# A change to a kernel

A Trainium2 kernel in raw Bass. Each change is traced through the code before it is run; then its result is given, and at the end why.

## The inputs

From the reference program:

~~~python
D_MODEL = 1024
BATCH = 1
SEQ = 512
DEPTH = 4
N_MIXERS = 3
D_FF = 4 * D_MODEL
Q_BLOCK = 128
ROPE_BASE = 10000.0
EPS = 1e-6
NEG_INF = -1e30
MLA_HEADS = 8
MLA_Q_RANK = 256
MLA_KV_RANK = 128
MLA_NOPE = 128
MLA_ROPE = 64
MLA_V = 128
SB_HEADS = 16
SB_HEAD_DIM = D_MODEL // SB_HEADS
RET_HEADS = 4
RET_KEY_DIM = D_MODEL // RET_HEADS
RET_VAL_DIM = 2 * D_MODEL // RET_HEADS
RET_CHUNK = 128
N_MLA_LAYERS = (DEPTH + 2) // 3
N_SB_LAYERS = (DEPTH + 1) // 3
N_RET_LAYERS = DEPTH // 3
DEPTH_2 = 1
HEAD_DIM = 64
ROPE_DIMS = HEAD_DIM // 4
ROPE_THETA = 500000.0
NORM_EPS = 1e-6
NEG_INF_2 = -1e30
NSA_HEADS = 8
NSA_KV_GROUPS = 2
NSA_Q_PER_KV = NSA_HEADS // NSA_KV_GROUPS
CMP_BLOCK = 32
CMP_STRIDE = 16
CMP_HIDDEN = 256
SLC_BLOCK = 64
SLC_TOPN = 16
FORCE_SCORE = 1e3
WIN = 512
NSA_QBLOCK = 64
DIL_PATTERNS = ((128, 1), (512, 4), (2048, 16))
DIL_GROUPS = len(DIL_PATTERNS)
DIL_HEADS_PER_GROUP = 4
DIL_WIDTH = DIL_HEADS_PER_GROUP * HEAD_DIM
DIL_BLOCK = 128
def setup_inputs(seed=0):
    out = dict(first_inputs(seed))
    for name, value in second_inputs(seed + 1).items():
        if name != "x":
            out[name + "_2"] = value
    return out
def setup_inputs(seed=0):
    import zlib
    import numpy as np
    out = dict(_drawn_inputs(seed))
    spreads = {}
    factors = {'mla_q_norm': 4.087,
     'ret_gn_g': 2.841,
     'norm1_g_2': 5.163,
     'nsa_q_norm_2': 8.0,
     'nsa_k_norm_2': 8.0,
     'cmp_pe_k_2': 8.0,
     'cmp_pe_v_2': 7.553,
     'dil_q_norm_2': 8.0,
     'dil_k_norm_2': 8.0,
     'norm2_g_2': 13.544}
    for name, (base, spread) in spreads.items():
        noise = np.random.default_rng([zlib.crc32(name.encode()), seed]).standard_normal(out[name].shape)
        drawn = base * np.exp(spread * noise) if base else spread * noise
        out[name] = __import__('jax').numpy.asarray(drawn.astype(out[name].dtype))
    for name, factor in factors.items():
        out[name] = (out[name] * factor).astype(out[name].dtype)
    return out
~~~

## The kernel

This version passes the check below. Parts that the changes do not touch are left out, as marked.

~~~python
from collections import Counter, namedtuple
from contextlib import ExitStack
import numpy as np
import concourse.bass as bass
from concourse import mybir
T = 512
D = 1024
P = 128
C = D // P
TB = T // P
FF = 4 * D
LAYERS = 4
# ... lines 13 to 21 left out
NSA_H, NSA_G, HD = 8, 2, 64
N_CMP = (T - 32) // 16 + 1
# ... lines 24 to 28 left out
BLOCK = 16
SPARSE = 128
# ... lines 31 to 53 left out
ARENA = 52
# ... lines 55 to 87 left out
def slots_of(stage):
    return {"mla": 4 + 1 + 1 + 3 + 8, "sb": 32, "ret": 64, "ffn": 64,
            "nsa": 20 + 4 + 8 + 1 + 4 + 1 + 16 + 6 + 8, "peer": 8 + 256}[stage[0]]
STICK = (((0, 3, 0), (0, 1, P)), ((1, 3, 0), (1, 1, P)), ((0, 2, 0), (1, 2, 2 * P)), ((0, 0, 0),), ((1, 0, 0),))
PAIR = len(STICK)
MERGE_ORDER = tuple(range(5, 16)) + tuple(range(5))
MERGE_EARLY = 10
# ... lines 95 to 100 stand in the diff
    ACT, ALU, AX = mybir.ActivationFunctionType, mybir.AluOpType, mybir.AxisListType
    n_slots = sum(slots_of(s) for s in stages)
    ctx = ExitStack()
    with ctx:
# ... lines 105 to 111 left out
        arena = rows[:, 0:ARENA, :]
        y = rows[:, ARENA:ARENA + C, :]
        rinv = rows[:, ARENA + C, :]
        tmp = rows[:, ARENA + C + 1, :]
# ... lines 116 to 126 left out
        gates = scalars[:, 11 * C:11 * C + TB * 24].rearrange("p (a n) -> p a n", a=TB)
        same = sb("same", [P, 8 * E2_PART], f16)
# ... lines 129 to 135 left out
        lat = sb("lat", [P, 6, TB])
        kv_root, q_root, kv_inv, q_inv, q_neg, row_bias = (lat[:, i, :] for i in range(6))
        ps = ctx.enter_context(nc.psum_tensor("ps", [P, 8, T], f32))
        ident, rot_mla, rot_nsa, window = (mat[:, i, :] for i in range(4))
# ... lines 140 to 145 left out
        arena16 = arena[:, :, :].bitcast(f16).rearrange("p c (a t) -> p c a t", a=2)
# ... lines 147 to 153 left out
        def v(name, i=0, n=1):
            return vec[:, VEC_AT[name] + i:VEC_AT[name] + i + n]
        def const(kind, name):
            at = PHASE_OFFSET.get(kind, 0)
            for k, w in PHASE_WIDTHS[kind].items():
                if k == name:
                    return pc[:, at:at + w]
                at += w
            raise KeyError(name)
# ... lines 163 to 223 left out
        s_score = sem("scores")
        s_masked = sem("masked")
        s_prob = sem("exponentials")
        s_normed = sem("probs")
        s_pt = sem("probs_transposed")
        s_ptc = sem("probs_copied")
        s_pv = sem("mixed_values")
        s_o = sem("head_out")
# ... lines 232 to 280 left out
        def mla_rows():
            rows = []
            for hd in range(MLA_H):
                half = slice(64 * (hd % 2), 64 * (hd % 2) + 64)
                for qb in range(TB):
                    q = slice(qb * P, qb * P + P)
                    n = (qb + 1) * P
                    products = [(arena[:, hd, q], arena[:, 12 + hd, 0:n]),
                                (arena[half, 8 + hd // 2, q], arena[half, 28, 0:n])]
                    values = [(P, arena[:, 20 + 2 * kb:22 + 2 * kb, :]
                               .rearrange("p a t -> p (a t)")[:, hd * P:hd * P + P]) for kb in range(qb + 1)]
                    mask = const("mla", "causal")[:, (TB - 1 - qb) * P:T]
                    rows.append(Row([Seg(products, n, mask, values)], None, None, hd, qb, True, True,
                                    arena16[:, hd] if qb == TB - 1 else None, 0, P))
            return rows
# ... lines 296 to 324 stand in the diff
                for qb in range(TB):
                    q = slice(qb * P, qb * P + P)
                    n = (qb + 1) * P
                    pair = []
                    for odd in range(2):
                        half = slice(64 * odd, 64 * odd + 64)
                        segs = []
# ... lines 332 to 340 left out
        cmp_k = arena[:, 48, 0:32]
        cmp_v = arena[:, 48, 64:192]
        cmp_h = arena[:, 48, 192:192 + 8 * 32].rearrange("p (a c) -> p a c", a=8)
        def nat(kb):
            return arena[:, 20 + 2 * kb:22 + 2 * kb, :].rearrange("p a t -> p (a t)")
# ... lines 346 to 390 left out
        def column(cols, k):
# ... lines 392 to 406 left out
                             [arena[:, 46, :], arena[:, 47, :], arena[:, 49, :]],
                             [arena[:, 50, :], arena[:, 51, :], arena[:, 6, :]]], 1, None)
        def probs(places, i):
            return places.probs[i % len(places.probs)]
# ... lines 411 to 417 stand in the diff
        def _(sp):
            def one(n, freed):
                if n >= RING:
                    sp.wait_ge(freed, n - RING + 1)
# ... lines 422 to 447 left out
            def late(c):
# ... lines 449 to 490 left out
        def _(pool):
            def weights_low(j, loops=0):
                pool.wait_ge(s_whigh, loops + (j + 1))
                nc.gpsimd.tensor_tensor(halves[:, j % RING, 1, :], ring[:, j % RING, :], halves[:, j % RING, 0, :],
                                        ALU.subtract).then_inc(s_wlow, 1)
# ... lines 496 to 511 left out
            for n, stage in enumerate(stages):
# ... lines 513 to 522 left out
                if stage[0] == "sb":
                    lows(done, end + 24 + AHEAD)
                    done = end + 24 + AHEAD
                    for n in range(SB_H // 2 * PAIR):
                        pool.wait_ge(s_logh, n + 1)
                        pair = stick_log16[:, PAIR * (n // PAIR % 2) + n % PAIR]
# ... lines 529 to 571 left out
        def _(pe):
# ... lines 573 to 601 left out
            def token_norms(place, inverse=mean_inv):
                seen["minv"] += 1
                pe.wait_ge(s_minv, seen["minv"])
                for tb in range(TB):
                    mm = nc.tensor.matmul(ps[:, place, tb * P:tb * P + P], inverse[:, tb:tb + 1].to_broadcast([P, P]),
                                          ident, start=True, stop=True)
# ... lines 608 to 688 left out
            def row_blocks(rows, places, late):
# ... lines 690 to 693 left out
                for i in range(len(rows) + lag + 2):
# ... lines 695 to 704 left out
                    if lag <= i < len(rows) + lag:
# ... lines 706 to 710 left out
                        for sg in r.segs:
# ... lines 712 to 714 left out
                            src = probs(places, i - lag)
# ... lines 716 to 721 left out
                    if i >= lag + 2:
# ... lines 723 to 729 left out
                        pt = turned(places, i - lag - 2)
                        todo = [(s, kb, nk, va) for s, sg in enumerate(r.segs) for kb, (nk, va) in enumerate(sg.values)]
# ... lines 732 to 824 left out
            def stick_breaking():
# ... lines 826 to 831 left out
                def logits(p, units, head=0):
# ... lines 833 to 836 left out
                    def score(u, c, kb, at):
                        half = slice(64 * c, 64 * c + 64)
# ... lines 839 to 861 left out
                def suffix(p, u):
                    pe.wait_ge(s_logl, PAIR * p + max(u, 2) + 1)
                    b = ps[:, (PAIR * p + u) % 6, :]
                    todo = [(suffix16, at, part) for c, kb, at in STICK[u] for part in logs(p, c, kb)]
# ... lines 866 to 871 left out
                def mixed(p):
                    pe.wait_ge(s_stick, PAIR * p + PAIR)
                    if p >= 2:
                        pe.wait_ge(s_o, p - 1 + seen["group"])
# ... lines 876 to 882 left out
                    mm.then_inc(s_pv, 1)
# ... lines 884 to 902 left out
                pe.wait_ge(s_o, seen["group"])
                linear([arena16[:, k] for k in range(C)], 8, after=output_norm)
            def retention():
                input_norm(h)
                for hd in range(RET_H):
# ... lines 908 to 911 left out
                    for kb in range(TB):
# ... lines 913 to 919 left out
                        mm.then_inc(s_score, 1)
# ... lines 921 to 924 left out
                    for m in range(4):
                        n = seen["rv"]
                        if n >= 2:
                            pe.wait_ge(s_o, seen["group"] - 1)
                        for kb in range(TB):
                            mm = nc.tensor.matmul(ps[:, 6 + n % 2, kb * P:T],
                                                  arena[:, 20 + kb, m * P:m * P + P],
                                                  arena[:, 28 + kb, 0:T - kb * P],
                                                  start=(kb == 0), stop=(kb == TB - 1), skip_group_check=True)
                        mm.then_inc(s_pv, 1)
                        seen["rv"] += 1
                        seen["group"] += 1
                    sum_squares([y[:, 4 + k, :] for k in range(4)])
                wait(s_gated, "gated", RET_H * 4)
                linear([arena16[:, k] for k in range(16)], 8, after=output_norm)
            def pair_rows(pairs, places, fill):
                lag, n = places.lag, len(pairs)
# ... lines 942 to 948 stand in the diff
                                if g >= 3:
                                    pe.wait_ge(s_masked, base_mask + g - 2)
                                a, b = sg.products[0]
                                nc.tensor.matmul(ps[:, g % 3, 0:sg.keys], a, b, start=True, stop=True)\
# ... lines 953 to 966 stand in the diff
                                src = probs(places, 2 * (i - lag) + c)
                                lo = T // 2 * c if shared else 0
                                for kb, (nk, _) in enumerate(row.segs[s].values):
                                    mm = nc.tensor.transpose(
                                        ps[0:nk, 3 + (g - base_pt) % 2, lo + kb * P:lo + kb * P + P],
                                        src[:, at + kb * P:at + kb * P + nk], ident)
                                if c or not shared:
                                    mm.then_inc(s_pt, 1)
                                    seen["pt"] += 1
                            at += pair[0].segs[s].keys
# ... lines 977 to 982 stand in the diff
                        seen["ptc"] += 1 if narrow(pair) else 2 * len(pair[0].segs)
                        pe.wait_ge(s_ptc, seen["ptc"])
                        todo = [(s, kb) for s, sg in enumerate(pair[0].segs) for kb in range(len(sg.values))]
                        for k, (s, kb) in enumerate(todo):
                            for c, row in enumerate(pair):
                                nk, va = row.segs[s].values[kb]
                                pt = turned(places, 2 * (i - lag - 1) + c)[s]
# ... lines 990 to 1000 stand in the diff
                first = seen["tile"]
                def stat(m):
                    if m in unit_rows:
                        u = unit_rows.index(m)
# ... lines 1005 to 1055 left out
                for kind in range(2):
                    for m in range(2):
                        linear(inputs, 1)
                        some_turns(1)
# ... lines 1060 to 1069 stand in the diff
                        some_turns(1)
                        linear(inputs, 1)
                linear(inputs, 1)
                w = ring[:, slot(), :]
                b = bank()
                pe.wait_ge(s_evac, compressed)
                for g in range(NSA_G):
                    for m in range(2):
                        mm = nc.tensor.matmul(b[64 * g:64 * g + 64, 0:N_CMP], w[:, 64 * m:64 * m + 64],
# ... lines 1079 to 1139 left out
            def experts():
# ... lines 1141 to 1149 left out
                for kind, m in head_order()[2:]:
                    if kind == "q":
                        linear([h16[:, k] for k in range(C)], m + 1, begun=m)
                    else:
                        pe.wait_ge(s_evac, t0 + head_tiles(("q", m)))
                        for c in range(2):
                            b = bank()
                            half = slice(64 * c, 64 * c + 64)
# ... lines 1158 to 1271 left out
        def _(act):
# ... lines 1273 to 1373 left out
            def row_blocks(rows, places):
                base_row, base_pv = seen["row"], seen["pv"]
                gi = 0
                lag = places.lag
                for i in range(len(rows) + lag + 3):
                    if i < len(rows):
                        r = rows[i]
                        keys = sum(sg.keys for sg in r.segs)
                        buf = probs(places, i)[:, 0:keys]
# ... lines 1383 to 1451 left out
            def ffn(with_ada):
# ... lines 1453 to 1455 left out
                with act.Fori(0, FF // P // 8) as i:
                    for j in range(8):
# ... lines 1458 to 1469 left out
                        nc.scalar.activation(hidden[:, bass.ds(i * 8 + j, 1), 0, :]
                                             .rearrange("p o t -> p (o t)"), relu, ACT.Copy).then_inc(s_hid, 1)
# ... lines 1472 to 1492 left out
            def stick_breaking():
# ... lines 1494 to 1500 left out
                def softplus(p, u):
                    n = PAIR * p + u
                    buf = stick_e[n % 4]
                    act.wait_ge(s_zc, n + 1)
                    nc.scalar.activation(buf, buf, ACT.Exp).then_inc(s_ac, 1)
                    seen["ac"] += 1
                    act.wait_ge(s_ac, seen["ac"])
                    nc.scalar.activation(buf, buf, ACT.Ln, bias=1.0).then_inc(s_sp, 1)
                def weights(p, u):
                    if u == 0 and p >= 2:
                        act.wait_ge(s_pv, seen["pv"] + p - 1)
# ... lines 1512 to 1514 left out
                for p in range(SB_H // 2 + 1):
# ... lines 1516 to 1525 left out
                    if p:
                        act.wait_ge(s_pv, seen["pv"] + p)
                        nc.scalar.activation(arena16[:, p - 1, 0], ps[:, 6 + (p - 1) % 2, :], ACT.Copy).then_inc(s_oh, 1)
# ... lines 1529 to 1533 left out
            def tokens_copy(dst, tb):
# ... lines 1535 to 1538 left out
                nc.scalar.activation(dst, ps[:, t % LIN_BANKS, :], ACT.Copy, scale=1.0 / W_SCALE).then_inc(s_evac, 1)
            def retention():
# ... lines 1541 to 1543 left out
                for hd in range(RET_H):
# ... lines 1545 to 1548 left out
                    if hd:
                        act.wait_ge(s_gated, 4 * hd)
                    for m in range(4):
                        weighted(arena[:, 24 + m, :], 1, func=ACT.Silu)
                    for m in range(4):
                        seen["pv"] += 1
                        act.wait_ge(s_pv, seen["pv"])
                        b = ps[:, 6 + m % 2, :]
                        square(y[:, 4 + m, :], b)
                        nc.scalar.activation(y[:, m, :], b, ACT.Copy).then_inc(s_o, 1)
                    rms(rinv, 2 * D // RET_H)
                seen["rot"] += 4 * RET_H
                output(2)
            def pair_rows(pairs, places, between):
                lag, n = places.lag, len(pairs)
# ... lines 1564 to 1570 stand in the diff
                            act.wait_ge(s_masked, seen["mask"] + 2 * len(row.segs) - 1 + c)
                            nc.scalar.activation(buf, buf, ACT.Exp, scale=-1.0, bias=small[:, at % 8:at % 8 + 1],
                                                 accum_out=small[:, 8 + at % 8:9 + at % 8]).then_inc(s_prob, 1)
                        seen["mask"] += 2 * len(pairs[i][0].segs)
                    if lag <= i < n + lag:
# ... lines 1576 to 1582 stand in the diff
                            nc.scalar.activation(
                                turned_pair(places, i - lag)[0:nk, :, 0:width],
# ... lines 1585 to 1591 stand in the diff
                                nk, width = row.segs[s].values[0][0], P * len(row.segs[s].values)
                                nc.scalar.activation(turned(places, 2 * (i - lag) + c)[s][0:nk, 0:width],
# ... lines 1594 to 1604 stand in the diff
                act.wait_ge(s_gains, 3)
                feed(seen["used"] + AHEAD)
                for m in range(20):
                    b = tile(1)
# ... lines 1609 to 1645 left out
                nc.scalar.activation(y[:, 7, 0:N_CMP], b[:, 0:N_CMP], ACT.Square, scale=1.0 / W_SCALE).then_inc(s_sq, 1)
# ... lines 1647 to 1682 left out
            def experts():
# ... lines 1684 to 1750 left out
                for f in range(FOLD):
                    half = slice(f * SPARSE, (f + 1) * SPARSE)
# ... lines 1753 to 1805 left out
        def _(dve):
            seen = Counter()
            def link(ins):
                seen["vd"] += 1
                ins.then_inc(s_vd, 1)
                dve.wait_ge(s_vd, seen["vd"])
# ... lines 1812 to 1814 left out
            def mul(out_, a, b):
                return nc.vector.tensor_tensor(out_, a, b, ALU.mult)
            def add(out_, a, b):
                return nc.vector.tensor_tensor(out_, a, b, ALU.add)
# ... lines 1819 to 2033 left out
            def angles(inv, parts=(0, 1)):
# ... lines 2035 to 2038 left out
                for i in parts:
# ... lines 2040 to 2044 left out
                    src = y[:, 0, :]
                    for part in TWO_PI:
                        link(nc.vector.scalar_tensor_tensor(out=r, in0=k, scalar=-part, in1=src, op0=ALU.mult,
                                                            op1=ALU.add))
                        src = r
# ... lines 2050 to 2056 left out
            def row_blocks(rows, places, between):
                base_row, base_pt = seen["row"], seen["pt"]
                done_pt = []
                gi = 0
                lag = places.lag
                for i in range(len(rows) + lag + 4):
                    if i < len(rows):
# ... lines 2064 to 2068 left out
                        buf = probs(places, i)
# ... lines 2070 to 2086 left out
                    if 1 <= i < len(rows) + 1:
                        r = rows[i - 1]
                        keys = sum(sg.keys for sg in r.segs)
                        buf = probs(places, i - 1)[:, 0:keys]
                        total = small[:, 4 + (i - 1) % 4:5 + (i - 1) % 4]
                        inv = small[:, 8 + (i - 1) % 4:9 + (i - 1) % 4]
# ... lines 2093 to 2100 left out
            def mla():
                first = seen["mla"] == 0
                for k, name in enumerate(("q_norm", "q_norm", "kv_norm")):
                    own = latent_gains[k]
# ... lines 2105 to 2153 left out
            def ffn(with_ada):
# ... lines 2155 to 2171 left out
                if with_ada:
                    for n in range(ADA_PIECES):
# ... lines 2174 to 2176 left out
                        nc.vector.tensor_tensor(ada_low[:, piece], ada_sum[:, piece], ada_high[:, piece],
                                                ALU.subtract).then_inc(s_adal, 1)
# ... lines 2179 to 2191 left out
            def ada_groups(m):
                for g in (2 * m - 2, 2 * m - 1):
                    seen["adag"] += 1
                    dve.wait_ge(s_adag, seen["adag"])
                    own = tmp.rearrange("p (a n) -> p a n", n=P)
                    diagonal = ident.rearrange("p (a n) -> p a n", a=1).to_broadcast([P, TB, P])
                    mul(own, ps[:, 6 + g % 2, :].rearrange("p (a n) -> p a n", n=P), diagonal).then_inc(s_adax, 1)
                    dve.wait_ge(s_adax, seen["adag"])
                    link(nc.vector.tensor_reduce(out=mod[:, TB * g:TB * g + TB], in_=own, axis=AX.X, op=ALU.add))
            def stick_breaking():
# ... lines 2202 to 2205 left out
                for dst, src in ((suffix16, const("sb", "suffix")), (minus16, const("sb", "minus_ones")),
                                 (fill16, const("sb", "fill_future")), (ident16, ident)):
                    nc.vector.tensor_copy(dst, src).then_inc(s_sbc, 1)
# ... lines 2209 to 2223 left out
                for p in range(SB_H // 2 + 1):
# ... lines 2225 to 2234 left out
                    if p:
                        dve.wait_ge(s_oh, seen["group"] + 1)
                        nc.vector.tensor_tensor(arena16[:, p - 1, 1], ps[:, 6 + (p - 1) % 2, :], arena16[:, p - 1, 0],
                                                ALU.subtract).then_inc(s_o, 1)
                        seen["group"] += 1
                output(1)
            def retention():
# ... lines 2242 to 2248 left out
                for hd in range(RET_H):
                    tiles(4)
                    for a in (16, 18):
                        first, second = arena[:, a, :], arena[:, a + 1, :]
                        mul(y[:, 4, :], first, cos).then_inc(s_vd, 1)
                        mul(y[:, 5, :], second, sin).then_inc(s_vd, 1)
                        mul(y[:, 6, :], second, cos).then_inc(s_vd, 1)
                        seen["vd"] += 3
                        link(mul(y[:, 7, :], first, sin))
                        nc.vector.tensor_tensor(first, y[:, 4, :], y[:, 5, :], ALU.subtract).then_inc(s_rot, 1)
# ... lines 2259 to 2262 left out
                    for kb in range(TB):
                        w = T - kb * P
                        n = seen["seg"]
                        dve.wait_ge(s_score, n + 1)
                        mul(arena[:, 28 + kb, 0:w], ps[:, 4 + kb % 2, 0:w], decay[:, 0:w]).then_inc(s_dec, 1)
                        seen["seg"] += 1
                    tiles(4 + 4 + 1)
                    inverse(rinv)
                    for m in range(4):
                        link(scaled(y[:, m, :], y[:, m, :], v("gn_g", 4 * hd + m), rinv[:, :]))
                        link(mul(y[:, m, :], y[:, m, :], arena[:, 24 + m, :]))
                        halve(arena16[:, 4 * hd + m], y[:, m, :], s_vd, s_gated)
                output(1)
            def pair_rows(pairs, places):
# ... lines 2277 to 2288 stand in the diff
                                sg, rw = row.segs[s], 2 * i + c
                                seen["seg"] += 1
                                dve.wait_ge(s_score, seen["seg"])
                                low = small[:, rw % 8:rw % 8 + 1]
                                if s:
                                    dve.wait_ge(s_masked, seen["mask"] - 1)
                                nc.vector.tensor_tensor_reduce(
                                    out=probs(places, rw)[:, at:at + sg.keys],
                                    in0=ps[:, (seen["seg"] - 1 - base_seg) % 3, 0:sg.keys], in1=sg.mask, scale=-1.0,
                                    scalar=3.0e38 if s == 0 else low, op0=ALU.add, op1=ALU.min, accum_out=low)\
                                    .then_inc(s_masked, 1)
                                seen["mask"] += 1
                                if c or not narrow(pairs[i]):
# ... lines 2302 to 2326 stand in the diff
                nc.vector.tensor_scalar(every, every, 1.0 / W_SCALE, None, ALU.mult).then_inc(s_gains, 1)
                dve.wait_ge(s_gains, 1)
                for name in ("nsa_q", "dil_q"):
                    gain_ = v(name, 0, VEC_WIDTHS[name])
                    nc.vector.tensor_scalar(gain_, gain_, HD ** -0.5, None, ALU.mult).then_inc(s_gains, 1)
                split_input("norm1")
                heads = ident[0:STATS, 0:STATS].rearrange("p (a o) -> p a o", o=1).to_broadcast([STATS, STATS, HD])
                nc.vector.tensor_copy(spreads[:, 0:STATS * HD].rearrange("p (a o) -> p a o", o=HD), heads)\
                    .then_inc(s_gains, 1)
                dve.wait_ge(s_phase, seen["phase"])
                tiles(8)
                for kind, name in enumerate(("pe_k", "pe_v")):
# ... lines 2339 to 2345 stand in the diff
                cos, sin = const("nsa", "cos"), const("nsa", "sin")
                def inverse_norms(n):
                    seen["statr"] += 1
                    dve.wait_ge(s_statr, seen["statr"])
                    nc.vector.reciprocal(y[0:STATS, 5, 0:n], y[0:STATS, 4, 0:n]).then_inc(s_rr, 1)
                def roped(u, chunk, cos_, sin_, n):
                    seen["spread"] += 1
                    dve.wait_ge(s_spread, seen["spread"])
                    link(mul(y[:, 6, 0:n], ps[:, 4 + u % 2, 0:n], sin_))
                    link(mul(chunk, chunk, cos_))
                    link(add(chunk, chunk, y[:, 6, 0:n]))
                    mul(chunk, chunk, ps[:, 6 + u % 2, 0:n]).then_inc(s_rope, 1)
                inverse_norms(T)
                for u in range(UNITS):
                    roped(u, arena[:, unit_rows[u], :], cos, sin, T)
                dve.wait_ge(s_rope, UNITS)
# ... lines 2362 to 2367 stand in the diff
                dve.wait_ge(s_used, base + 54)
                assert seen["tile"] == marks["up_tile"] and base + 54 == marks["up_used"]
                unit, ended, used = 0, marks["up_tl"], base + 54
                for m in range(8):
                    dve.wait_ge(s_sig, 2 * m + 2)
                    for depth, dst, weight in ((4, y[:, m, :], arena[:, 28 + m, :]),
# ... lines 2374 to 2378 left out
                        nc.vector.scalar_tensor_tensor(out=dst, in0=ps[:, seen["tile"] % LIN_BANKS, :],
                                                       scalar=1.0 / W_SCALE, in1=weight, op0=ALU.mult,
                                                       op1=ALU.mult).then_inc(s_evac, 1)
# ... lines 2382 to 2384 left out
                for m in range(C):
                    dve.wait_ge(s_used, base + 60 + m + 1)
                    nc.vector.scalar_tensor_tensor(out=x[:, m, :], in0=ps[:, 4 + m % 4, :], scalar=1.0 / W_SCALE,
                                                   in1=x[:, m, :], op0=ALU.mult, op1=ALU.add).then_inc(s_x, 1)
# ... lines 2389 to 2399 left out
            def experts():
# ... lines 2401 to 2409 left out
                for hd in range(PEER_H):
                    at = hd % 4
                    dve.wait_ge(s_evac, t0 + head_tiles(("s", hd)))
                    choose(lambda i: top_v[:, at, i // 2, i % 2, :], lambda i: top_i[:, at, i // 2, i % 2, :],
                           lambda i: key_scores[:, hd, i % 2, i // 2, :], 2 * TB)
                    for low, high, width, lo in ((0, 4, PEER_K, 0), (4, PEER_K, 3, 4 * PEER_K)):
                        shape = [P, TB, high - low, width]
                        step = PEER_K if low == 0 else 4
                        pairs = cand[:, :, lo:lo + (high - low) * step].rearrange("p b (i j) -> p b i j", j=step)
# ... lines 2419 to 2473 left out
                sums, inverse_ = gate_sums, gate_scales
# ... lines 2475 to 2492 left out
                pairs = [P, 8, P // 2, 2]
# ... lines 2494 to 2499 left out
                def doubled(j, part):
                    at = SPARSE + BLOCK * j
                    src = chosen[:, :, at:at + BLOCK].rearrange("p c (t o) -> p c t o", o=1)
                    nc.vector.tensor_copy(twice_[:, j % 2], src.to_broadcast([P, 4, BLOCK, 2])).then_inc(s_twice, 1)
                def one_hots(batch, part):
# ... lines 2505 to 2507 left out
                    buf = j % 2
# ... lines 2509 to 2531 left out
                def low(j, part):
# ... lines 2533 to 2535 left out
                    pair = acts16[:, lo:lo + E2_PART, :, j, :]
# ... lines 2537 to 2598 left out
                for s in range(E2_PART):
# ... lines 2600 to 2603 left out
                    if s == LAST_STEPS + 1:
                        dve.wait_ge(s_folded, 1)
                        sums = ps[:, 6:6 + C * SPARSE // T, :].rearrange("p b (c t) -> p (b c) t", t=SPARSE)
# ... lines 2607 to 2667 left out
    kind, layer = stage
# ... lines 2669 to 2685 left out
        for hd in range(RET_H):
# ... lines 2687 to 2699 left out
        pair = 0
# ... lines 2701 to 2709 left out
        both = np.concatenate([up, a["w_up_dil_2"]], 0)
# ... lines 2711 to 2718 left out
    inv = lambda n, dim: (np.float32(10000.0) ** (-np.arange(0, dim, 2, dtype=np.float32) / np.float32(dim)))
# ... lines 2720 to 2755 left out
        inv = np.float32(500000.0) ** (-(np.arange(8, dtype=np.float32) * 2.0 / 16)).astype(np.float32)
# ... lines 2757 to 2784 left out
    for kind in PHASE_WIDTHS:
# ... lines 2786 to 2802 left out
~~~

## The check

Each version is built for the chip and then run in the instruction-level simulator with its race detector on. The run must end, and the outputs must be finite and agree with the reference within bounds. A version can fail by a data race, a semaphore race, a deadlock, NaN or inf, wrong values, a read of memory that it has not written, or a refusal by the build. The simulator fills memory that was never written with NaN and refuses most reads of bytes that still belong to an earlier tile.

## Change 1, to the kernel above

~~~diff
--- before.py
+++ after.py
@@ -95,6 +95,7 @@
 MERGE_LATE = 16 - MERGE_EARLY
 MERGE_BANK = 7
 Seg = namedtuple("Seg", "products keys mask values")
+Compressed = namedtuple("Compressed", "group")
 Row = namedtuple("Row", "segs gate ok group qb start stop dest out_lo out_n")
 def build(nc, wstream, u_rows, v_rows, ada, ada_first, vecs, mats, phase, x_in, positions, out, stages):
     f32, f16, i32, u32 = mybir.dt.float32, mybir.dt.float16, mybir.dt.int32, mybir.dt.uint32
@@ -296,29 +297,30 @@
         def nsa_pairs():
             pairs = []
             for j in range(4):
+                pairs.append(Compressed(j))
                 for qb in range(TB):
                     q = slice(qb * P, qb * P + P)
                     n = (qb + 1) * P
-                    for br in range(3):
+                    for br in (1, 2):
                         pair = []
                         for g in range(NSA_G):
                             hd = 4 * g + j
                             half = slice(64 * g, 64 * g + 64)
-                            if br == 0:
-                                seg = Seg([(arena[half, j, q], cmp_k[half, 0:N_CMP])], N_CMP,
-                                          const("nsa", "cmp_mask")[:, 32 * qb:32 * qb + N_CMP],
-                                          [(N_CMP, cmp_v[0:N_CMP, 64 * g:64 * g + 64])])
-                            else:
-                                at = 128 * (br - 1) + 64 * g
-                                seg = Seg([(arena[half, j, q], arena[half, 3 + br, 0:n])], n,
-                                          const("nsa", "causal")[:, (TB - 1 - qb) * P:T],
-                                          [(P, nat(kb)[:, at:at + 64]) for kb in range(qb + 1)])
-                            ok = v("row_ok") if br == 0 and qb == 0 else None
-                            pair.append(Row([seg], gates[:, qb, 3 * hd + br:3 * hd + br + 1], ok, j, qb,
-                                            br == 0, br == 2, arena16[:, j] if qb == TB - 1 and br == 2 else None,
+                            at = 128 * (br - 1) + 64 * g
+                            seg = Seg([(arena[half, j, q], arena[half, 3 + br, 0:n])], n,
+                                      const("nsa", "causal")[:, (TB - 1 - qb) * P:T],
+                                      [(P, nat(kb)[:, at:at + 64]) for kb in range(qb + 1)])
+                            pair.append(Row([seg], gates[:, qb, 3 * hd + br:3 * hd + br + 1], None, j, qb,
+                                            False, br == 2, arena16[:, j] if qb == TB - 1 and br == 2 else None,
                                             64 * g, 64))
                         pairs.append(pair)
             return pairs
+        def compressed(buf):
+            return buf[:, 0:8 * 32].rearrange("p (a n) -> p a n", a=8)[:, :, 0:N_CMP]
+        def is_compressed(pair):
+            return isinstance(pair, Compressed)
+        def rows_before(pairs, i):
+            return sum(1 if is_compressed(pair) else 2 for pair in pairs[:i])
         def dil_pairs():
             pairs = []
             for c in range(2):
@@ -411,7 +413,7 @@
         def turned(places, i):
             return places.turned[i % len(places.turned)]
         def narrow(pair):
-            return len(pair[0].segs) == 1 and len(pair[0].segs[0].values) <= 2
+            return not is_compressed(pair) and len(pair[0].segs) == 1 and len(pair[0].segs[0].values) <= 2
         def turned_pair(places, i):
             return places.pairs[i % len(places.pairs)]
         @block.sync
@@ -942,7 +944,19 @@
                 base_seg, base_pt, base_row, base_mask = seen["seg"], seen["pt"], seen["row"], seen["mask"]
                 base_group, base_ptc = seen["group"], seen["ptc"]
                 for i in range(n + lag + 1):
-                    if i < n:
+                    if i < n and is_compressed(pairs[i]):
+                        for c in range(NSA_G):
+                            g = seen["seg"] - base_seg
+                            if g >= 3:
+                                pe.wait_ge(s_masked, base_mask + g - 2)
+                            half = slice(64 * c, 64 * c + 64)
+                            for qb in range(TB):
+                                mm = nc.tensor.matmul(ps[:, g % 3, 32 * qb:32 * qb + N_CMP],
+                                                      arena[half, pairs[i].group, qb * P:qb * P + P],
+                                                      cmp_k[half, 0:N_CMP], start=True, stop=True)
+                            mm.then_inc(s_score, 1)
+                            seen["seg"] += 1
+                    elif i < n:
                         for s in range(len(pairs[i][0].segs)):
                             for row in pairs[i]:
                                 sg, g = row.segs[s], seen["seg"] - base_seg
@@ -953,14 +967,26 @@
                                     .then_inc(s_score, 1)
                                 seen["seg"] += 1
                     fill(i, 0)
-                    if lag <= i < n + lag:
+                    if lag <= i < n + lag and is_compressed(pairs[i - lag]):
+                        pe.wait_ge(s_normed, base_row + rows_before(pairs, i - lag) + 1)
+                        for c in range(NSA_G):
+                            g = seen["pt"]
+                            if g - base_pt >= 2:
+                                pe.wait_ge(s_ptc, base_ptc + g - base_pt - 1)
+                            for qb in range(TB):
+                                at = 32 * (TB * c + qb)
+                                mm = nc.tensor.transpose(ps[0:N_CMP, 3 + (g - base_pt) % 2, qb * P:qb * P + P],
+                                                         probs(places, 2 * (i - lag))[:, at:at + N_CMP], ident)
+                            mm.then_inc(s_pt, 1)
+                            seen["pt"] += 1
+                    elif lag <= i < n + lag:
                         pair = pairs[i - lag]
                         at = 0
                         for s in range(len(pair[0].segs)):
                             for c, row in enumerate(pair):
                                 g = seen["pt"]
                                 if s == 0:
-                                    pe.wait_ge(s_normed, base_row + 2 * (i - lag) + c + 1)
+                                    pe.wait_ge(s_normed, base_row + rows_before(pairs, i - lag) + c + 1)
                                 shared = narrow(pair)
                                 if g - base_pt >= 2 and not (shared and c):
                                     pe.wait_ge(s_ptc, base_ptc + g - base_pt - 1)
@@ -977,6 +1003,18 @@
                     fill(i, 1)
                     if i >= lag + 1:
                         pair = pairs[i - lag - 1]
+                        if is_compressed(pair):
+                            if pair.group >= 2:
+                                pe.wait_ge(s_o, base_group + pair.group - 1)
+                            seen["ptc"] += 2
+                            pe.wait_ge(s_ptc, seen["ptc"])
+                            for c in range(NSA_G):
+                                mm = nc.tensor.matmul(ps[64 * c:64 * c + 64, 5 + pair.group % 2, :],
+                                                      cmp_v[0:N_CMP, 64 * c:64 * c + 64],
+                                                      turned(places, 2 * (i - lag - 1) + c)[0][0:N_CMP, :],
+                                                      start=True, stop=False, skip_group_check=True)
+                            mm.then_inc(s_pv, 1)
+                            continue
                         group = pair[0].group
                         if pair[0].qb == 0 and pair[0].start and group >= 2:
                             pe.wait_ge(s_o, base_group + group - 1 - pairs[0][0].group)
@@ -990,11 +1028,11 @@
                                 mm = nc.tensor.matmul(
                                     ps[row.out_lo:row.out_lo + 64, 5 + group % 2, row.qb * P:row.qb * P + P], va,
                                     pt[0:nk, kb * P:kb * P + P], start=(row.start and k == 0),
-                                    stop=(row.stop and k == len(todo) - 1))
+                                    stop=(row.stop and k == len(todo) - 1), skip_group_check=True)
                         mm.then_inc(s_pv, 1)
-                seen["row"] += 2 * n
+                seen["row"] += rows_before(pairs, n)
                 seen["mask"] += seen["seg"] - base_seg
-                seen["group"] += len({p[0].group for p in pairs})
+                seen["group"] += len({p[0].group for p in pairs if not is_compressed(p)})
                 pe.wait_ge(s_o, seen["group"])
             def nsa():
                 input_norm(h)
@@ -1060,10 +1098,10 @@
                         b = bank()
                         for late in range(2):
                             w = slot()
-                            src = arena16[:, 44 + 2 * kind + late].rearrange("p a (g c s) -> p a g c s", g=NSA_G, s=8)
+                            src = arena16[:, 44 + 2 * kind + late].rearrange("p a (s g c) -> p a s g c", g=NSA_G, s=8)
                             for t in range(8):
                                 mm = split_tile(b[:, 0:2 * N_CMP].rearrange("p (g c) -> p g c", g=NSA_G), w,
-                                                slice(t * P, t * P + P), src[:, :, :, late:late + N_CMP, t],
+                                                slice(t * P, t * P + P), src[:, :, t, :, late:late + N_CMP],
                                                 late + t == 0, late == 1 and t == 7)
                             mm.then_inc(s_used, 1)
                         compressed = seen["tile"]
@@ -1564,7 +1602,12 @@
                 base_row, base_pv, base_pt = seen["row"], seen["pv"], seen["pt"]
                 for i in range(n + lag + 2):
                     between(i)
-                    if i < n:
+                    if i < n and is_compressed(pairs[i]):
+                        buf = compressed(probs(places, 2 * i))
+                        seen["mask"] += 2
+                        act.wait_ge(s_masked, seen["mask"])
+                        nc.scalar.activation(buf, buf, ACT.Exp).then_inc(s_prob, 1)
+                    elif i < n:
                         for c, row in enumerate(pairs[i]):
                             at = 2 * i + c
                             buf = probs(places, at)[:, 0:sum(sg.keys for sg in row.segs)]
@@ -1576,7 +1619,14 @@
                         pair = pairs[i - lag]
                         if 2 * (i - lag) >= len(places.turned):
                             act.wait_ge(s_pv, base_pv + i - lag - len(places.turned) // 2 + 1)
-                        if narrow(pair):
+                        if is_compressed(pair):
+                            for c in range(NSA_G):
+                                g = seen["pt"]
+                                act.wait_ge(s_pt, g + 1)
+                                nc.scalar.activation(turned(places, 2 * (i - lag) + c)[0][0:N_CMP, :],
+                                                     ps[0:N_CMP, 3 + (g - base_pt) % 2, :], ACT.Copy).then_inc(s_ptc, 1)
+                                seen["pt"] += 1
+                        elif narrow(pair):
                             g = seen["pt"]
                             act.wait_ge(s_pt, g + 1)
                             nk, width = pair[0].segs[0].values[0][0], P * len(pair[0].segs[0].values)
@@ -1585,7 +1635,7 @@
                                 ps[0:nk, 3 + (g - base_pt) % 2, :].rearrange("p (c n) -> p c n", c=2)[:, :, 0:width],
                                 ACT.Copy).then_inc(s_ptc, 1)
                             seen["pt"] += 1
-                        for s in range(0 if narrow(pair) else len(pair[0].segs)):
+                        for s in range(0 if is_compressed(pair) or narrow(pair) else len(pair[0].segs)):
                             for c, row in enumerate(pair):
                                 g = seen["pt"]
                                 act.wait_ge(s_pt, g + 1)
@@ -1594,11 +1644,12 @@
                                                      ps[0:nk, 3 + (g - base_pt) % 2, 0:width], ACT.Copy)\
                                     .then_inc(s_ptc, 1)
                                 seen["pt"] += 1
-                    if i >= lag + 2 and pairs[i - lag - 2][0].dest is not None:
+                    if i >= lag + 2 and not is_compressed(pairs[i - lag - 2]) \
+                            and pairs[i - lag - 2][0].dest is not None:
                         row = pairs[i - lag - 2][0]
                         act.wait_ge(s_pv, base_pv + i - lag - 1)
                         nc.scalar.activation(row.dest[:, 0], ps[:, 5 + row.group % 2, :], ACT.Copy).then_inc(s_oh, 1)
-                seen["row"] += 2 * n
+                seen["row"] += rows_before(pairs, n)
                 seen["pv"] += n
             def nsa():
                 split_input(None)
@@ -2277,12 +2328,30 @@
                 lag, n = places.lag, len(pairs)
                 base_row, base_pt, base_seg = seen["row"], seen["pt"], seen["seg"]
                 done_pt = []
+                largest, sums, scales = [lat[:, 2 * k:2 * k + 2, :].rearrange("p a n -> p (a n)") for k in range(3)]
+                def each_row_of(column):
+                    return column.rearrange("p (a o) -> p a o", o=1).to_broadcast([P, 8, N_CMP])
                 for i in range(n + lag + 3):
                     if i < n:
-                        nsegs = len(pairs[i][0].segs)
                         for c in range(2):
                             if 2 * i + c >= len(places.probs):
                                 dve.wait_ge(s_pt, done_pt[2 * i + c - len(places.probs)])
+                    if i < n and is_compressed(pairs[i]):
+                        buf = compressed(probs(places, 2 * i))
+                        mask = const("nsa", "cmp_mask").rearrange("p (a n) -> p a n", a=TB)[:, :, 0:N_CMP]
+                        for c in range(NSA_G):
+                            score = ps[:, (seen["seg"] - base_seg) % 3, 0:TB * 32]
+                            seen["seg"] += 1
+                            dve.wait_ge(s_score, seen["seg"])
+                            link(add(buf[:, TB * c:TB * c + TB], score.rearrange("p (a n) -> p a n", a=TB)[:, :, 0:N_CMP],
+                                     mask))
+                        seen["mask"] += 2
+                        seen["pt"] += 2
+                        done_pt += [seen["pt"], seen["pt"]]
+                        link(nc.vector.tensor_reduce(out=largest, in_=buf, axis=AX.X, op=ALU.max))
+                        nc.vector.tensor_tensor(buf, buf, each_row_of(largest), ALU.subtract).then_inc(s_masked, 2)
+                    elif i < n:
+                        nsegs = len(pairs[i][0].segs)
                         at = 0
                         for s in range(nsegs):
                             for c, row in enumerate(pairs[i]):
@@ -2302,25 +2371,33 @@
                                     seen["pt"] += 1
                             at += pairs[i][0].segs[s].keys
                         done_pt += [seen["pt"] - int(not narrow(pairs[i])), seen["pt"]]
-                    if i >= lag + 3 and pairs[i - lag - 3][0].dest is not None:
+                    if i >= lag + 3 and not is_compressed(pairs[i - lag - 3]) \
+                            and pairs[i - lag - 3][0].dest is not None:
                         row = pairs[i - lag - 3][0]
                         dve.wait_ge(s_oh, seen["group"] + 1)
                         nc.vector.tensor_tensor(row.dest[:, 1], ps[:, 5 + row.group % 2, :], row.dest[:, 0],
                                                 ALU.subtract).then_inc(s_o, 1)
                         seen["group"] += 1
-                    if 1 <= i < n + 1:
+                    if 1 <= i < n + 1 and is_compressed(pairs[i - 1]):
+                        buf = compressed(probs(places, 2 * (i - 1)))
+                        dve.wait_ge(s_prob, base_row + rows_before(pairs, i))
+                        link(nc.vector.tensor_reduce(out=sums, in_=buf, axis=AX.X, op=ALU.add))
+                        link(nc.vector.reciprocal(scales, sums))
+                        own = gates.rearrange("p a (c n) -> p c a n", c=2)[:, :, :, 3 * pairs[i - 1].group]
+                        by_head = scales.rearrange("p (c a) -> p c a", c=2)
+                        link(mul(by_head, by_head, own))
+                        mul(buf, buf, each_row_of(scales)).then_inc(s_normed, 1)
+                    elif 1 <= i < n + 1:
                         at = 2 * (i - 1) % 8
-                        dve.wait_ge(s_prob, base_row + 2 * i)
+                        dve.wait_ge(s_prob, base_row + rows_before(pairs, i))
                         link(nc.vector.reciprocal(small[:, 16 + at:18 + at], small[:, 8 + at:10 + at]))
                         for c, row in enumerate(pairs[i - 1]):
                             rw = 2 * (i - 1) + c
                             buf = probs(places, rw)[:, 0:sum(sg.keys for sg in row.segs)]
                             inv = small[:, 16 + rw % 8:17 + rw % 8]
-                            if row.ok is not None:
-                                link(mul(inv, inv, row.ok))
                             nc.vector.tensor_scalar(buf, buf, inv, 1.0 if row.gate is None else row.gate,
                                                     ALU.mult, ALU.mult).then_inc(s_normed, 1)
-                seen["row"] += 2 * n
+                seen["row"] += rows_before(pairs, n)
             def nsa():
                 base = seen["used"]
                 every = v("nsa_q", 0, 10)
@@ -2339,7 +2416,7 @@
                     raw = arena[:, 6 + kind, :].rearrange("p (c s) -> p c s", s=8)
                     for late in range(2):
                         pos = v(name, 8 * late, 8).rearrange("p (o s) -> p o s", o=1).to_broadcast([P, T // 8, 8])
-                        link(add(tmp.rearrange("p (c s) -> p c s", s=8), raw, pos))
+                        link(add(tmp.rearrange("p (s c) -> p c s", s=8), raw, pos))
                         halve(arena16[:, 44 + 2 * kind + late], tmp, s_vd, s_pe)
                         seen["pe"] += 1
                         dve.wait_ge(s_pe, seen["pe"])
@@ -2362,6 +2439,8 @@
                 inverse_norms(N_CMP)
                 roped(UNITS, cmp_k[:, 0:N_CMP], cos[:, 31:T:16], sin[:, 31:T:16], N_CMP)
                 tiles(12 + 4 + 4 + 2 + 4 + 1 + MERGE_EARLY)
+                first_gates = gates[:, 0, 0:24:3]
+                link(nc.vector.tensor_scalar(first_gates, first_gates, v("row_ok"), None, ALU.mult))
                 pair_rows(nsa_pairs(), nsa_places)
                 pair_rows(dil_pairs(), dil_places)
                 tiles(MERGE_LATE)
~~~

### Trace

1. Hunks in the diff's order.
   - A `Compressed` type is added.
   - `nsa_pairs` now gives one `Compressed(j)` plus 8 pairs per group, 36 items in place of 48. Helpers `compressed`, `is_compressed` and `rows_before` appear.
   - `narrow` excludes the new item.
   - PE scores: 4 matmuls of 31 columns into bank g % 3, one `s_score` per head.
   - PE transposes: 4 per head into bank 3 or 4, with `s_pt`.
   - PE mix: a 512-column matmul per head into bank 5 + group % 2, with `s_pv`.
   - PE compression MLP: `src` is read as `(s g c)` in place of `(g c s)`.
   - ACT: one Exp per item, two copies into `turned`, and the `dest` guard.
   - DVE: scratch in `lat`, an add, max, subtract with `s_masked` += 2, sum, reciprocal, gate, `s_normed`.
   - DVE `nsa`: the position add writes `tmp` through a new view, and `row_ok` goes into `gates`.

2. Are the score banks safe? Item 0 uses g = 0, 1 (banks 0, 1) and the next pair uses g = 2, 3. At g = 3 PE waits for `s_masked` at base + 1, met when the subtract adds 2. That comes after both linked adds have read the banks. Each group has 2 + 16 = 18 scores, so group 1 starts at g = 18, 19. These wait for base + 16 and base + 17, from pairs DVE has already handled. No cycle. The Trainium skill states that compute semaphores increment by 1. It does not say that an amount of 2 is refused, so this leaves a small build risk.

3. Do the row counts agree? `s_prob` and `s_normed` rise by 1 for the compressed item and by 2 for a pair. For i = 1 DVE waits base + `rows_before(pairs, 1)` = base + 1, and for i = 2 base + 3. PE waits +1 for item 0, then +2 and +3 for the two rows of item 1. The last value is 4 * 17 = 68 on all three engines through `seen["row"] += rows_before(pairs, n)`. Closed.

4. Transposes: `s_pt` += 2 and `s_ptc` += 2 per compressed item. PE adds 2 to `seen["ptc"]`, DVE appends `seen["pt"]` twice to `done_pt`, and ACT advances `pt` twice. The source column 32 * (TB * c + qb) matches row TB * c + qb of `compressed(buf)`: 4 rows of 32 per head, 31 used. The output [31, 128] at qb * 128 fills 512 columns, which ACT copies whole. Closed.

5. Does the accumulation survive? For c = 0 the matmul writes partitions 0-63 and for c = 1 partitions 64-127. By the Trainium skill's PSUM page, `first_mm` clears the bits of the bank in the quadrants written, so the two heads do not disturb each other. Both starts set the bits for all 512 columns. The later pairs have `start` False and add. Bank reuse at group 2 waits `s_o` at base_group + 1, the evacuation of group 0. `pairs[0][0].group` would fail on a `Compressed`, but NSA rows have `start` False, so the `and` stops before it. `continue` skips only the ordinary mix. Closed.

6. Softmax: the add gives score + mask, then max, subtract and Exp. A fully masked row gives equal values, sum 31, finite. `link` stands after each dependent DVE step. The gate view `"p a (c n) -> p c a n"` with n = 12 at 3 * group reaches column 12c + 3j = 3 * (4c + j), as before. `0:24:3` scales the branch-0 gates of qb 0 once, before use. Who wrote `gates`? Those lines are left out; the `tiles(...)` wait stands before the read. `lat` is named for MLA latents and its visible names have no NSA reader.

7. ACT guards: `s_pv` rises once per item, so base_pv + i - lag - len // 2 + 1 still counts items. The `dest` wait base_pv + i - lag - 1 names item i - lag - 2 exactly. Closed.

8. The compressed inputs. DVE:
   `raw = arena[:, 6 + kind, :].rearrange("p (c s) -> p c s", s=8)` has shape [128, 64, 8], and `pos` is [128, 64, 8]. The output is `tmp.rearrange("p (s c) -> p c s", s=8)`, shape [128, 64, 8]. Does this move the data into s-major order?
   The output view walks addresses 64s + c with s innermost: element k = 8c + s of the stream goes to column 64s + c. The inputs deliver element k = 8c + s in order.
   By hand: k = 0 is (c 0, s 0) to column 0; k = 1 is (c 0, s 1) to column 64; k = 8 is (c 1, s 0) to column 1; k = 511 to column 511. `tmp` therefore holds s-major order. A transposing view would have to give (c, s) the address 64s + c, and this one does.

9. The reader: `src = arena16[:, 44 + 2 * kind + late].rearrange("p a (s g c) -> p a s g c", g=NSA_G, s=8)`, then `src[:, :, t, :, late:late + N_CMP]`. For t = 0, g = 0, late = 0 it reads columns 0..30. These hold c = 0..30 at s = 0, as the weights want. For t = 1, g = 0, c = 0 it reads column 64, which is c 0, s 1. `halve` copies all of `tmp`, so no later line reorders. All bytes are written and finite, and `s_pe` still orders the read.

10. Could the build stop this first? The output dims 64 x 8 equal the input dims 64 x 8, with 512 elements on both sides. The Trainium skill describes an operand as its own start address and step/count pairs and does not say that operand shapes must be equal. A shape check in the builder would not refuse it here.

11. Do these inputs matter? They feed both `cmp_k` and `cmp_v` through the MLP, for all 31 blocks and both groups. The position gains are scaled by about 8 and the compressed branch is gated into every head, so if their layout is wrong the error is far from rounding.

12. Weighing: the pair pipeline, banks and counts close. If there is a layout mismatch between the position add and its matmul reader, it is certain on every schedule. Expected result: finite but wrong outputs from scrambled compressed keys and values. The main alternative is a refusal at build over the `s_masked` amount of 2, a lesser risk.

Verdict before the run: it gives wrong values (chance of passing: 5 in 100).

### Result

The version passed the check. It also gave the right result on a Trainium2 chip.

## Why change 1 passed

A near version failed with a data race:

~~~text
PsumBankConflict: PSUM bank conflict (core 0): PE WRITE(ps) and the earlier PE WRITE(ps) both use PSUM bank 0, partitions 0-31, and nothing orders them: the earlier instruction is PE instruction #11959 and engine PE is only synchronized with PE instructions through #11955. PSUM collision: two Tensor Engine matmuls from different row tiles (stationary operands at SBUF partitions 0 and 64, tiling mode 64x128) write the same PSUM bank quadrant (partitions 0-127 and 0-127) without ordering. The PE array runs different row tiles of one tiling mode concurrently; on trn2 this is NRT error 1004 (PSUM_COLLISION) at 4 or more fp32 columns per matmul and silently wrong sums at 1-2 columns.
[cut]
~~~

From that version to this one:

~~~diff
--- before.py
+++ after.py
@@ -946,16 +946,15 @@
                 for i in range(n + lag + 1):
                     if i < n and is_compressed(pairs[i]):
-                        g = seen["seg"] - base_seg
-                        if g >= 3:
-                            pe.wait_ge(s_masked, base_mask + g - 2)
                         for c in range(NSA_G):
+                            g = seen["seg"] - base_seg
+                            if g >= 3:
+                                pe.wait_ge(s_masked, base_mask + g - 2)
                             half = slice(64 * c, 64 * c + 64)
                             for qb in range(TB):
-                                at = 32 * (TB * c + qb)
-                                mm = nc.tensor.matmul(ps[:, g % 3, at:at + N_CMP],
+                                mm = nc.tensor.matmul(ps[:, g % 3, 32 * qb:32 * qb + N_CMP],
                                                       arena[half, pairs[i].group, qb * P:qb * P + P],
                                                       cmp_k[half, 0:N_CMP], start=True, stop=True)
-                        mm.then_inc(s_score, 1)
-                        seen["seg"] += 1
+                            mm.then_inc(s_score, 1)
+                            seen["seg"] += 1
                     elif i < n:
                         for s in range(len(pairs[i][0].segs)):
@@ -1606,5 +1605,5 @@
                     if i < n and is_compressed(pairs[i]):
                         buf = compressed(probs(places, 2 * i))
-                        seen["mask"] += 1
+                        seen["mask"] += 2
                         act.wait_ge(s_masked, seen["mask"])
                         nc.scalar.activation(buf, buf, ACT.Exp).then_inc(s_prob, 1)
@@ -2340,16 +2339,16 @@
                     if i < n and is_compressed(pairs[i]):
                         buf = compressed(probs(places, 2 * i))
-                        mask = const("nsa", "cmp_mask").rearrange("p (o a n) -> p o a n", o=1, a=TB)[:, :, :, 0:N_CMP]
-                        score = ps[:, (seen["seg"] - base_seg) % 3, 0:8 * 32]
-                        seen["seg"] += 1
-                        seen["mask"] += 1
+                        mask = const("nsa", "cmp_mask").rearrange("p (a n) -> p a n", a=TB)[:, :, 0:N_CMP]
+                        for c in range(NSA_G):
+                            score = ps[:, (seen["seg"] - base_seg) % 3, 0:TB * 32]
+                            seen["seg"] += 1
+                            dve.wait_ge(s_score, seen["seg"])
+                            link(add(buf[:, TB * c:TB * c + TB], score.rearrange("p (a n) -> p a n", a=TB)[:, :, 0:N_CMP],
+                                     mask))
+                        seen["mask"] += 2
                         seen["pt"] += 2
                         done_pt += [seen["pt"], seen["pt"]]
-                        dve.wait_ge(s_score, seen["seg"])
-                        link(add(buf.rearrange("p (c a) n -> p c a n", c=2),
-                                 score.rearrange("p (c a n) -> p c a n", c=2, a=TB)[:, :, :, 0:N_CMP],
-                                 mask.to_broadcast([P, 2, TB, N_CMP])))
                         link(nc.vector.tensor_reduce(out=largest, in_=buf, axis=AX.X, op=ALU.max))
-                        nc.vector.tensor_tensor(buf, buf, each_row_of(largest), ALU.subtract).then_inc(s_masked, 1)
+                        nc.vector.tensor_tensor(buf, buf, each_row_of(largest), ALU.subtract).then_inc(s_masked, 2)
                     elif i < n:
                         nsegs = len(pairs[i][0].segs)
~~~

The easiest place to break is the compressed score block. `arena[half, pairs[i].group, ...]` starts at SBUF partition 0 for c = 0 and at 64 for c = 1, so the two heads are different row tiles. The message's rule, also on the skill's PSUM page, is that different row tiles of one tiling mode may not write one bank quadrant without ordering.

Here `g = seen["seg"] - base_seg` stands inside the `c` loop and `seen["seg"] += 1` ends each head. The heads take neighbouring banks `g % 3`, and the four `qb` matmuls in a bank share one row tile. Reuse three scores later waits on `s_masked` for `base_mask + g - 2`, after DVE has read the bank. The increment of 2 follows both linked adds, so g = 3 (threshold base + 1) passes only after both reads.

The near version computed `g` once and put both heads at `at = 32 * (TB * c + qb)` of one bank. The message names that pattern: rows 0 and 64, mode 64x128, bank 0. These matmuls are the likely pair, since it prints ids only. DVE and ACT changed with it: two `s_score` waits and a mask count of 2.

The trace in hindsight. The suspected layout mismatch carried the forecast. The printed view is `tmp.rearrange("p (s c) -> p c s", s=8)`, of the same shape as `raw`, and it gives (c, s) the address 64s + c, so there was no mismatch for step 12 to call "certain on every schedule". Step 11 then assumed the effect of a mismatch must exceed the check: "the error is far from rounding". No size was computed, and the bounds were never established. The pass refutes the forecast; whether the values are exactly right or only within bounds is not run separately.

Step 2 reached its result, "No cycle", on bank reuse alone. It never asked about row tiles, although `half = slice(64 * c, 64 * c + 64)` and `ps[:, g % 3, ...]` show both the hazard and its cure.

Steps 2 and 12 counted the `s_masked` increment of 2 as a build risk. The skill says compute semaphores increment by 1; the build and chip run accepted 2.

To carry over. When small matmuls are packed into shared PSUM banks, check the stationary operand's start partitions: unordered writes from row tiles 0 and 64 of one tiling mode may not share a bank quadrant. A suspected layout error supports a near-certain wrong-values forecast only after the views of writer and reader are checked against the printed lines.
